# Gated attention and gated linear recurrence block with RMS norms and projections

A Trainium2 kernel in raw Bass, and a series of changes to it. Each change is traced through the code, then its result is given.

The sync engine streams weight blocks into a ring of four `raw` slots; per projection step the scalar engine rounds one half-slot into `w_hi`, the vector engine stores the remainder in `w_lo`, and the tensor engine accumulates three partial products into the two halves of `acc`. The counters `w_landed`, `hi_ready`, `lo_ready` and `pe_done` order this ring. Between the steps, `hgrn_side` and `attn_side` do the work of one head, cut into pieces by step number, on the tensor, scalar and vector engines; its PSUM lies in `lev` (two banks), `mis` and `outp` (one bank each). Most pieces wait on a counter that the producing piece raises, often with a threshold formed by `hd(1)` or a multiple of the head index. Later loops gate and merge the two branches, project the result, add the residual and apply the final norm.

## The inputs

The reference program's inputs, by name, type and shape:

~~~text
x: float32 [1, 256, 4096]
norm_gain: float32 [1, 4096]
w_in: float32 [1, 4096, 21504]
attn_sinks: float32 [1, 16]
lb_logits: float32 [2, 2048]
hgrn_norm_gain: float32 [1, 2048]
w_up_attn: float32 [1, 2048, 4096]
w_up_hgrn: float32 [1, 2048, 4096]
w_out: float32 [1, 4096, 4096]
final_norm_gain: float32 [4096]
~~~

## The kernel

This version passes the check below. Parts that the changes do not touch are left out, as marked.

~~~python
from contextlib import ExitStack
import concourse.bass as bass
from concourse import mybir
P = 128
F32 = mybir.dt.float32
F32R = mybir.dt.float32r
ALU = mybir.AluOpType
ACT = mybir.ActivationFunctionType
AX_X = mybir.AxisListType.X
SEQ = 256
TT = SEQ // P
D = 4096
KT = D // P
HD = 128
HEADS = 16
KVH = 4
GH = 4
GROUPS = HEADS // GH
CHUNK = 64
CHUNKS = SEQ // CHUNK
BLK = GH * HD
WID = HEADS * HD
UT = WID // P
NB = D // BLK
EPS = 1e-6
SCALE = float(HD) ** -0.5
C_QA, C_KA, C_VA, C_ZA = 0, WID, WID + KVH * HD, WID + 2 * KVH * HD
C_QB = C_ZA + WID
C_FB, C_IB, C_ZB = C_QB + WID, C_QB + 2 * WID, C_QB + 3 * WID
C_GA = C_ZB + WID
C_GB = C_GA + D
HALVES = [CHUNK // 2 >> i for i in range(6)]
NL = len(HALVES)
L_G, L_END = NL, NL + 1
T_LEV = 0
T_AM = T_LEV + (NL + 1) * P
T_SCAN = T_AM + P + SEQ
T_ID = T_SCAN + SEQ
T_MEAN = T_ID + P
T_ALL = T_MEAN + P
RING = 4
N_HG = GROUPS * 4 * KT
N_KV = N_HG + 2 * KT
N_AT = N_KV + GROUPS * 2 * KT
N_GATE = 2 * KT + 2 * UT
N_MERGE = N_AT + NB * N_GATE
Y_AT = [0, 2] + [GH * (j - 1) for j in range(2, NB)]
def count(base, per=0, it=0):
    def c(k=0, unit=1):
        if isinstance(it, int):
            return (base + per * it + k) // unit
        assert per % unit == 0
        return it * (per // unit) + (base + k) // unit
    return c
def build(nc, x, norm_gain, w_in, attn_sinks, lb_logits, hgrn_norm_gain, w_up_attn, w_up_hgrn,
          w_out, final_norm_gain, tables, out):
    ctx = ExitStack()
    with ctx:
        def sb(name, shape, dt=F32):
            return ctx.enter_context(nc.sbuf_tensor(name, shape, dt))
        def sem(name):
            return ctx.enter_context(nc.semaphore(name))
# ... lines 63 to 81 left out
        def at(base, name, shape, dt=F32):
            n = 4
            for s in shape[1:]:
                n *= s
            return nc.alloc_sbuf_tensor_at(name, shape, dt, offset=base), base + n
# ... lines 87 to 127 left out
        acc = ctx.enter_context(nc.psum_tensor("acc", [P, 2, 2 * BLK], F32))
        lev = ctx.enter_context(nc.psum_tensor("lev", [P, 2 * 512], F32))
        mis = ctx.enter_context(nc.psum_tensor("mis", [P, 512], F32))
        outp = ctx.enter_context(nc.psum_tensor("outp", [P, 512], F32))
# ... lines 132 to 168 left out
        def level_scores(t, i):
            m = HALVES[i]
            return lev[:, t * 512 + i * CHUNK:t * 512 + (i + 1) * CHUNK].rearrange("p (c m) -> p c m", m=m)
        def late_half(ap, i):
            return ap.rearrange("p (c two m) -> p c two m", two=2, m=HALVES[i])[:, :, 1, :]
        def diag_scores(t):
            return lev[:, t * 512 + NL * CHUNK:t * 512 + NL * CHUNK + P]
        spots = [lev[:, 0:512], lev[:, 512:1024], mis[:, :], outp[:, :]]
        kv_spot = [mis[:, 0:HD], outp[:, SEQ:SEQ + HD], mis[:, HD:2 * HD]]
        def heads(slot):
            return proj[:, bass.ds(slot, 1), :].rearrange("p one (h t) -> p (one h) t", h=GH)
        def flat(slot):
            return proj[:, bass.ds(slot, 1), :].rearrange("p one n -> p (one n)")
        def rows(slot):
            return proj[:, bass.ds(slot, 1), :].rearrange("p one (t n) -> p (one t) n", t=TT)
        block = ctx.enter_context(nc.Block())
        @block.sync
        def _(sp):
            for t in range(TT):
# ... lines 188 to 190 left out
                if t == 0:
                    sp.dma_start(vrow[0:32, :], norm_gain.rearrange("a (c p) -> (a c) p", p=P)).then_inc(vec_in, 16)
                    sp.dma_start(vrow[32:64, :], lb_logits.rearrange("a (c p) -> (a c) p", p=P)).then_inc(vec_in, 16)
                    sp.dma_start(vrow[64:80, :], hgrn_norm_gain.rearrange("a (c p) -> (a c) p", p=P)).then_inc(vec_in, 16)
                    sp.dma_start(sink[:, :], attn_sinks.broadcast_to([P, HEADS])).then_inc(sink_in, 16)
                    sp.dma_start(tab[:, T_ID:], tables[:, T_ID:]).then_inc(ident_in, 16)
            def load_steps(n, w, col, steps, first=0):
                with sp.Fori(0, steps // (2 * RING)) as c:
                    for r in range(RING):
                        sp.wait_ge(lo_ready, c * (2 * RING) + n(2 * r - 2 * RING + 2))
                        sp.dma_start(raw[:, r, :, :], w[:, bass.ds(c * (2 * RING) + (first + 2 * r), 2), bass.ds(col, BLK)]
                                     ).then_inc(w_landed[r], 16)
            def load_first(w, col):
                for r in range(RING):
                    sp.dma_start(raw[:, r, :, :], w[:, 2 * r:2 * r + 2, bass.ds(col, BLK)]).then_inc(w_landed[r], 16)
                sp.dma_start(tab[:, 0:T_ID], tables[:, 0:T_ID]).then_inc(tab_in, 16)
                with sp.Fori(1, KT // (2 * RING)) as c:
                    for r in range(RING):
                        sp.wait_ge(lo_ready, c * (2 * RING) + (2 * r - 2 * RING + 2))
                        sp.dma_start(raw[:, r, :, :], w[:, bass.ds(c * (2 * RING) + 2 * r, 2), bass.ds(col, BLK)]
                                     ).then_inc(w_landed[r], 16)
# ... lines 212 to 228 left out
            def load_tail(n, par):
                cols = bass.ds(n * BLK, BLK)
                sp.dma_start(xr[:, :, cols], x_rows[:, :, cols]).then_inc(xr_in[par], 16)
                sp.dma_start(fgain[:, cols], fgain_rows[:, cols]).then_inc(xr_in[par], 16)
# ... lines 233 to 250 left out
        def _(pe):
            def step_t(n, k, par, r_hi, r_lo, kt, last, free):
# ... lines 253 to 256 left out
                for c in range(GH):
# ... lines 258 to 261 left out
                    nc.tensor.matmul(o, w_hi[:, s, cols], r_lo[:, kt, :], start=False, stop=False)
                    m = nc.tensor.matmul(o, w_lo[:, s, cols], r_hi[:, kt, :], start=False, stop=last and c % 2 == 1)
                m.then_inc(pe_done, 1)
            def step_r(n, k, par, kt, last, free):
                s = k % RING
                if kt == 0 and free is not None:
                    pe.wait_ge(*free)
                pe.wait_ge(lo_ready, n(k + 1))
                for t in range(TT):
                    o = acc[:, par, t * BLK:(t + 1) * BLK]
                    tok = slice(t * P, (t + 1) * P)
                    nc.tensor.matmul(o, h_hi[:, kt, tok], w_hi[:, s, :], start=kt == 0, stop=False)
                    nc.tensor.matmul(o, h_lo[:, kt, tok], w_hi[:, s, :], start=False, stop=False)
                    m = nc.tensor.matmul(o, h_hi[:, kt, tok], w_lo[:, s, :], start=False, stop=last)
                m.then_inc(pe_done, 1)
            def levels(t):
                tok = slice(t * P, (t + 1) * P)
                for i, m in enumerate(HALVES):
                    late = decay[:, i, tok].rearrange("p (c two m) -> p c two m", two=2, m=m)[:, :, 1, :]
                    nc.tensor.matmul(level_scores(t, i), decay[:, i, tok], late, start=True, stop=True)
                return tok
            def hgrn_side(k, hd, slot, b):
                if k == 14:
                    pe.wait_ge(dec_mul, hd(1))
                    for t in range(TT):
                        m = nc.tensor.transpose(mis[:, t * P:(t + 1) * P], decay[:, L_END, t * P:(t + 1) * P], ident)
                    m.then_inc(kd_tr, 1)
                if k == 14 or k == 18:
                    t = (k - 14) // 4
                    tok = levels(t)
                    nc.tensor.matmul(diag_scores(t), kf[:, tok], heads(slot + 1)[:, b, tok],
                                     start=True, stop=True).then_inc(levels_done, 1)
                if k == 18:
                    pe.wait_ge(kd_copied, hd(1))
                    pe.wait_ge(iv_done, hd(1))
                    for c in range(CHUNKS - 1):
                        part = slice((c % 2) * CHUNK, (c % 2 + 1) * CHUNK)
                        m = nc.tensor.matmul(kv_spot[c], kd_t[part, c // 2, :], iv[part, c // 2, :],
                                             start=True, stop=True)
                    m.then_inc(kv_done, 1)
                if k == 22:
                    pe.wait_ge(att_done, hd(0) * 2 + 2)
                    pe.wait_ge(st_done[-1], hd(1))
                    for t in range(TT):
                        nc.tensor.matmul(outp[:, t * P:(t + 1) * P], iv[:, t, :], at_m[:, t, :], start=True, stop=False)
                        for c in range(max(1, 2 * t), 2 * t + 2):
                            cols = slice(c * CHUNK, (c + 1) * CHUNK)
                            m = nc.tensor.matmul(outp[:, cols], state[:, c - 1, :], qg[:, cols],
                                                 start=False, stop=c == 2 * t + 1)
                    m.then_inc(ho_done, 1)
                if k == 24:
                    pe.wait_ge(osq_done, hd(1))
                    nc.tensor.matmul(mis[:, 0:SEQ], tab[:, T_MEAN:T_MEAN + P], osq[:, :],
                                     start=True, stop=True).then_inc(mean_done, 1)
            def attn_side(k, hd, g):
                if k == 1:
                    pe.wait_ge(qvw_done, hd(1))
                    keys = k_att[:, bass.ds(g, 1), :].rearrange("p one t -> p (one t)")
                    nc.tensor.matmul(lev[:, 0:P], qw[:, 0:P], keys[:, 0:P], start=True, stop=True)
                    nc.tensor.matmul(lev[:, P:P + SEQ], qw[:, P:SEQ], keys, start=True, stop=True).then_inc(score_done, 1)
                if k == 8:
                    pe.wait_ge(p_norm, hd(1))
                    for i in range(3):
                        m = nc.tensor.transpose(mis[:, i * P:(i + 1) * P], s_sb[:, i * P:(i + 1) * P], ident)
                    m.then_inc(p_tr, 1)
                if k == 11:
                    pe.wait_ge(pt_copied, hd(1))
                    nc.tensor.matmul(outp[:, 0:P], vw[:, 0, :], p_t[:, 0, :], start=True, stop=True)
                    nc.tensor.matmul(outp[:, P:SEQ], vw[:, 0, :], p_t[:, 1, :], start=True, stop=False)
                    nc.tensor.matmul(outp[:, P:SEQ], vw[:, 1, :], p_t[:, 2, :], start=False, stop=True).then_inc(pv_done, 1)
            pe.wait_ge(vec_in, 48)
            pe.wait_ge(ident_in, 16)
            nc.tensor.transpose(outp[:, 0:80], vrow[0:80, :], ident[0:80, 0:80]).then_inc(vec_tr, 1)
            def input_pair(p):
                pe.wait_ge(x_scaled, p + 1)
# ... lines 337 to 342 left out
                for i in range(2):
                    for t in range(TT):
                        kt = 2 * p + i
                        m = nc.tensor.transpose(spots[p % 4][:, (i * TT + t) * P:(i * TT + t + 1) * P],
                                                x_in[:, t, kt * P:(kt + 1) * P], ident)
                m.then_inc(x_tr, 1)
            def hgrn_group(n, g, hd, slot, side):
                before = [(i_copied, g), (silu_done, g * 2), (sig_f_done, g + 1), (silu_done, g * 2 + 1)]
                for b in range(4):
                    free = before[b] if side or b >= 2 else None
                    for k in range(KT):
# ... lines 354 to 360 left out
                        if side:
                            hgrn_side(k, lambda i, b=b: hd(b + i), slot, b)
                        elif b == 0 and k % 2 == 0 and k // 2 + 3 < KT // 2:
                            input_pair(k // 2 + 3)
# ... lines 365 to 381 left out
            def attn_blocks(n, hd, g):
                before = [(qa_copied, g + 1), (silu_done, g + (2 * GROUPS + 1))]
                for b in range(2):
                    for k in range(KT):
                        kk = b * KT + k
                        step_t(n, kk, b % 2, h_hi, h_lo, k, k == KT - 1, before[b])
                        attn_side(k % 16, lambda i, u=kk // 16: hd(u + i), g)
# ... lines 389 to 406 left out
            def project(n, before, first):
                for b in range(2):
                    for k in range(KT):
                        if first and b == 0 and k % GH == 0:
                            pe.wait_ge(y_lo_done, k // GH + 1)
                        step_r(n, b * KT + k, b, k, k == KT - 1, before[b])
# ... lines 413 to 416 left out
        def _(act):
            def round_step(n, k, fresh=False):
                if k % 2 == 0:
                    act.wait_ge(w_landed[(k // 2) % RING], (n(k, 2 * RING) + 1) * 16)
                if not (fresh and k < RING):
                    act.wait_ge(pe_done, n(k - RING + 1))
                nc.scalar.activation(w_hi[:, k % RING, :], raw[:, (k // 2) % RING, k % 2, :], ACT.Copy).then_inc(hi_ready, 1)
            def silu(dst, par, n_end):
                act.wait_ge(pe_done, n_end)
                nc.scalar.activation(dst, acc[:, par, :], ACT.Silu).then_inc(silu_done, 1)
            def hgrn_epilogue(b, par, n_end, slot):
                if b == 2:
                    act.wait_ge(pe_done, n_end)
                    nc.scalar.activation(flat(slot + 2), acc[:, par, :], ACT.Copy).then_inc(i_copied, 1)
                elif b == 0:
                    act.wait_ge(pe_done, n_end)
                    nc.scalar.activation(flat(slot), acc[:, par, :], ACT.Sigmoid).then_inc(sig_f_done, 1)
                else:
                    silu(flat(slot + b), par, n_end)
            def hgrn_side(k, hd, g1, slot, b):
                if k == 11:
                    if b == 0:
                        act.wait_ge(i_copied, g1)
                    nc.scalar.activation(iv[:, :, :], rows(slot + 2)[:, :, b * HD:(b + 1) * HD], ACT.Copy).then_inc(iv_done, 1)
                if k == 2:
                    act.wait_ge(fg_done, hd(1))
                    nc.scalar.activation(gl[:, :], fg[:, :], ACT.Ln).then_inc(ln_done, 1)
                if k in (7, 9):
                    act.wait_ge(dec_args, hd(1))
                    part = decay[:, (k - 7) * 2:(k - 7) * 2 + 4, :]
                    nc.scalar.activation(part, part, ACT.Exp).then_inc(dec_done, 1)
                if k == 16:
                    act.wait_ge(kd_tr, hd(1))
                    nc.scalar.activation(kd_t[:, :, :], mis[:, 0:TT * P].rearrange("p (t d) -> p t d", t=TT), ACT.Copy
                                         ).then_inc(kd_copied, 1)
                if k == 24:
                    act.wait_ge(ho_done, hd(1))
                    nc.scalar.activation(osq[:, :], outp[:, 0:SEQ], ACT.Square).then_inc(osq_done, 1)
                if k == 26:
                    act.wait_ge(mean_done, hd(1))
                    nc.scalar.activation(rs[:, :], mis[:, 0:SEQ], ACT.Sqrt, bias=eps_t[:, :]).then_inc(root_done, 1)
                if k == 31:
                    act.wait_ge(bb2_done, hd(1))
                    nc.scalar.activation(b_hi[:, bass.ds(hd(0), 1), :].rearrange("p one t -> p (one t)"), bb2[:, :], ACT.Copy
                                         ).then_inc(b_hi_done, 1)
            def attn_side(k, hd, g):
                if k == 5:
                    act.wait_ge(negm_done, hd(1))
                    cuts = (slice(0, P), slice(P, P + SEQ))
                    for t in range(TT):
                        nc.scalar.activation(s_sb[:, cuts[t]], s_sb[:, cuts[t]], ACT.Exp, bias=negm[:, t:t + 1],
                                             accum_out=rowsum[:, t:t + 1])
                    nc.scalar.activation(esink[:, 0:TT], negm[:, 0:TT], ACT.Exp, bias=sink[:, bass.ds(hd(0), 1)]).then_inc(p_exp, 1)
                if k == 10:
                    act.wait_ge(p_tr, hd(1))
                    nc.scalar.activation(p_t[:, :, :], mis[:, 0:3 * P].rearrange("p (i t) -> p i t", i=3), ACT.Copy).then_inc(pt_copied, 1)
                if k == 14:
                    act.wait_ge(aa_done, hd(1))
                    nc.scalar.activation(a_hi[:, bass.ds(hd(0), 1), :].rearrange("p one t -> p (one t)"), aa[:, :], ACT.Copy
                                         ).then_inc(a_hi_done, 1)
            def attn_load(k, hd, g, qslot, b):
                if k == 0:
                    act.wait_ge(qa_copied, g + 1)
                    act.wait_ge(kv_copied, 2)
                    nc.scalar.activation(qw[:, :], heads(qslot)[:, b, :], ACT.Copy, scale=SCALE)
                    nc.scalar.activation(vw[:, :, :], v_att[:, :, bass.ds(g * HD, HD)], ACT.Copy).then_inc(qvw_done, 1)
            act.wait_ge(sink_in, 16)
            act.wait_ge(eps_set, 1)
            nc.scalar.activation(small[:, 0:1], eps_t[:, :], ACT.Sqrt)
            for i in range(4):
                t, half = i // 2, i % 2
# ... lines 488 to 491 left out
                nc.scalar.activation(sq_x[:, 0:width], x_in[:, t, half * (D // 2):half * (D // 2) + width], ACT.Square,
                                     accum_out=small[:, 10 + 3 * t + half:11 + 3 * t + half]).then_inc(xsq, 1)
            act.wait_ge(xs_sum, 1)
            nc.scalar.activation(small[:, 6:8], small[:, 4:6], ACT.Sqrt, scale=1.0 / D, bias=eps_t[:, :]).then_inc(xs_root, 1)
            act.wait_ge(xs_rs, 1)
            for p in range(3):
                cols = slice(2 * p * P, 2 * (p + 1) * P)
                nc.scalar.activation(x_in[:, 1, cols], x_in[:, 1, cols], ACT.Copy, scale=small[:, 9:10]).then_inc(x_scaled_1, 1)
            act.wait_ge(vec_ready, 1)
            def input_pair(p):
                act.wait_ge(x_tr, p + 1)
                for i in range(2):
                    kt = 2 * p + i
                    m = nc.scalar.activation(h_hi[:, kt, :], spots[p % 4][:, i * SEQ:(i + 1) * SEQ], ACT.Copy, scale=vec[:, kt:kt + 1])
                m.then_inc(h_hi_done, 1)
            round_step(count(0), 0, fresh=True)
            round_step(count(0), 1, fresh=True)
            input_pair(0)
            def hgrn_group(n, hd, g, slot, prev_slot, side, first=False):
                for b in range(4):
                    for k in range(KT):
# ... lines 513 to 581 left out
            def project(n, first, a):
                for b in range(2):
                    for k in range(KT):
                        if first and b == 0 and k in Y_AT:
                            j = Y_AT.index(k)
                            act.wait_ge(y_done, j + 1)
                            nc.scalar.activation(h_hi[:, j * GH:(j + 1) * GH, :], heads(j), ACT.Copy).then_inc(y_hi_done, 1)
                        round_step(n, b * KT + k)
                        if k == 6 and not (first and b == 0):
                            squares(a(b - 1))
            def squares(i):
                for t in range(TT):
                    act.wait_ge(res_done, i * 2 + (t + 1))
                    m = nc.scalar.activation(sq_o[:, :], xr[:, t, bass.ds(i * BLK, BLK)], ACT.Square,
                                             accum_out=ssq[:, t, bass.ds(i, 1)])
                    m.then_inc(rsq_done, 1)
                    act.wait_ge(rsq_done, i * 2 + (t + 1))
            project(count(N_MERGE), True, count(0))
            with act.Fori(1, NB // 2) as m:
                project(count(N_MERGE, 2 * KT, m), False, count(0, 2, m))
            nc.scalar.activation(small[:, 6:7], eps_t[:, :], ACT.Sqrt)
            squares(NB - 1)
            act.wait_ge(fs_sum, 1)
            nc.scalar.activation(small[:, 2:4], small[:, 0:2], ACT.Sqrt, scale=1.0 / D, bias=eps_t[:, :]).then_inc(fs_root, 1)
            act.wait_ge(fs_rs, 1)
            act.wait_ge(gained, NB)
            for i in range(4):
                cols = slice(i * (D // 4), (i + 1) * (D // 4))
                nc.scalar.activation(xr[:, 1, cols], xr[:, 1, cols], ACT.Copy, scale=small[:, 5:6]).then_inc(fin_s, 1)
        @block.vector
        def _(dve):
            def rest_step(n, k):
                dve.wait_ge(hi_ready, n(k + 1))
                nc.vector.tensor_tensor(w_lo[:, k % RING, :], raw[:, (k // 2) % RING, k % 2, :],
                                        w_hi[:, k % RING, :].bitcast(F32), ALU.subtract).then_inc(lo_ready, 1)
            def hgrn_side(k, hd, f_count, z_count, slot, b):
                if k == 0:
                    dve.wait_ge(sig_f_done, f_count)
                    dve.wait_ge(lb_ready, 2)
                    f = heads(slot)[:, b, :]
                    nc.vector.tensor_scalar(fg[:, :], f, oml[:, bass.ds(hd(0), 1)], lb[:, bass.ds(hd(0), 1)], ALU.mult, ALU.add).then_inc(fg_done, 1)
                    dve.wait_ge(fg_done, hd(1))
                    nc.vector.tensor_scalar(kf[:, :], fg[:, :], -1.0, 1.0, ALU.mult, ALU.add).then_inc(kf_done, 1)
                if k == 3:
                    dve.wait_ge(ln_done, hd(1))
                    nc.vector.tensor_tensor_scan(g_view, tab[:, T_SCAN:T_SCAN + SEQ], gl[:, :], 0.0, ALU.mult, ALU.add).then_inc(g_done, 1)
                if k in (4, 5, 6):
                    if k == 4:
# ... lines 630 to 642 left out
                if k in (10, 11, 12, 13):
                    qh = heads(slot + 1)[:, b, :]
                    if k in (10, 12):
                        dve.wait_ge(dec_done, hd(0) * 2 + (k - 8) // 2)
                    if k == 10:
                        dve.wait_ge(kf_done, hd(1))
                        dve.wait_ge(silu_done, z_count - 1)
                    for i in (() if k == 13 else (2 * (k - 10), 2 * (k - 10) + 1)):
                        m = HALVES[i]
                        dv = decay[:, i, :].rearrange("p (c two m) -> p c two m", two=2, m=m)
                        kv = kf[:, :].rearrange("p (c two m) -> p c two m", two=2, m=m)
                        qv = qh.rearrange("p (c two m) -> p c two m", two=2, m=m)
                        nc.vector.tensor_tensor(dv[:, :, 0, :], dv[:, :, 0, :], kv[:, :, 0, :], ALU.mult)
                        nc.vector.tensor_tensor(dv[:, :, 1, :], dv[:, :, 1, :], qv[:, :, 1, :], ALU.mult)
                    if k == 13:
                        nc.vector.tensor_tensor(qg[:, :], g_view, qh, ALU.mult)
                        nc.vector.tensor_tensor(decay[:, L_END, :], decay[:, L_END, :], kf[:, :], ALU.mult).then_inc(dec_mul, 1)
                if k in (16, 20):
                    t = (k - 16) // 4
                    dve.wait_ge(levels_done, hd(0) * 2 + (t + 1))
                    for i in range(NL):
                        own = late_half(tab[:, T_LEV + i * P:T_LEV + (i + 1) * P], i)
                        nc.vector.tensor_tensor(late_half(lev_m[:, i, :], i), level_scores(t, i), own, ALU.mult)
                    nc.vector.tensor_tensor(lev_m[:, NL, :], diag_scores(t), tab[:, T_LEV + NL * P:T_LEV + (NL + 1) * P],
                                            ALU.mult).then_inc(masked, 1)
                if k in (17, 21):
                    t = (k - 17) // 4
                    dve.wait_ge(masked, hd(0) * 2 + (t + 1))
                    nc.vector.tensor_reduce(at_m[:, t, :], lev_m[:, :, :].rearrange("p l t -> p t l"), AX_X, ALU.add).then_inc(att_done, 1)
                if k == 21:
                    dve.wait_ge(kv_done, hd(1))
                    nc.vector.tensor_copy(state[:, 0, :], kv_spot[0]).then_inc(st_done[0], 1)
                    for c in range(1, CHUNKS - 1):
                        dve.wait_ge(st_done[c - 1], hd(1))
                        end = g_view[:, c * CHUNK + CHUNK - 1:c * CHUNK + CHUNK]
                        nc.vector.scalar_tensor_tensor(state[:, c, :], state[:, c - 1, :], end, kv_spot[c],
                                                       ALU.mult, ALU.add).then_inc(st_done[c], 1)
                if k == 25:
                    dve.wait_ge(osq_done, hd(1))
                    dve.wait_ge(silu_done, z_count)
                    nc.vector.scalar_tensor_tensor(bb1[:, :], outp[:, 0:SEQ], vec[:, bass.ds(hd(64), 1)], heads(slot + 3)[:, b, :],
                                                   ALU.mult, ALU.mult).then_inc(bb1_done, 1)
                if k in (27, 28):
                    dve.wait_ge(root_done, hd(1))
                    tok = slice((k - 27) * P, (k - 26) * P)
                    nc.vector.reciprocal(rs[:, tok], rs[:, tok]).then_inc(rs_done, 1)
                if k == 29:
                    dve.wait_ge(rs_done, hd(0) * 2 + 2)
                    dve.wait_ge(bb1_done, hd(1))
                    nc.vector.tensor_tensor(bb2[:, :], bb1[:, :], rs[:, :], ALU.mult).then_inc(bb2_done, 1)
                if k == 31:
                    dve.wait_ge(b_hi_done, hd(1))
                    hi = b_hi[:, bass.ds(hd(0), 1), :].rearrange("p one t -> p (one t)").bitcast(F32)
                    nc.vector.tensor_tensor(b_lo[:, bass.ds(hd(0), 1), :].rearrange("p one t -> p (one t)"), bb2[:, :], hi,
                                            ALU.subtract).then_inc(b_lo_done, 1)
            def attn_side(k, hd, z_count, zslot, b):
                cuts = (slice(0, P), slice(P, P + SEQ))
                if k == 3:
                    dve.wait_ge(score_done, hd(1))
                    nc.vector.tensor_tensor(s_sb[:, :], lev[:, 0:P + SEQ], tab[:, T_AM:T_AM + P + SEQ], ALU.add).then_inc(s_masked, 1)
                if k == 4:
                    dve.wait_ge(s_masked, hd(1))
                    nc.vector.reduce_max(mx[:, 0:1], s_sb[:, cuts[0]], AX_X)
                    nc.vector.reduce_max(mx[:, 1:2], s_sb[:, cuts[1]], AX_X).then_inc(mx_done, 1)
                    dve.wait_ge(mx_done, hd(1))
                    nc.vector.tensor_scalar(negm[:, 0:TT], mx[:, 0:TT], sink[:, bass.ds(hd(0), 1)], -1.0, ALU.max, ALU.mult
                                            ).then_inc(negm_done, 1)
                if k == 6:
                    dve.wait_ge(p_exp, hd(1))
                    nc.vector.tensor_tensor(den[:, 0:TT], rowsum[:, 0:TT], esink[:, 0:TT], ALU.add).then_inc(den_done, 1)
                    dve.wait_ge(den_done, hd(1))
                    nc.vector.reciprocal(rden[:, 0:TT], den[:, 0:TT]).then_inc(rden_done, 1)
                if k == 7:
                    dve.wait_ge(rden_done, hd(1))
                    nc.vector.tensor_scalar(s_sb[:, cuts[0]], s_sb[:, cuts[0]], rden[:, 0:1], None, ALU.mult)
                    nc.vector.tensor_scalar(s_sb[:, cuts[1]], s_sb[:, cuts[1]], rden[:, 1:2], None, ALU.mult).then_inc(p_norm, 1)
                if k == 13:
                    dve.wait_ge(pv_done, hd(1))
                    dve.wait_ge(silu_done, z_count)
                    nc.vector.tensor_tensor(aa[:, :], outp[:, 0:SEQ], heads(zslot)[:, b, :], ALU.mult).then_inc(aa_done, 1)
                if k == 15:
                    dve.wait_ge(a_hi_done, hd(1))
                    hi = a_hi[:, bass.ds(hd(0), 1), :].rearrange("p one t -> p (one t)").bitcast(F32)
                    nc.vector.tensor_tensor(a_lo[:, bass.ds(hd(0), 1), :].rearrange("p one t -> p (one t)"), aa[:, :], hi,
                                            ALU.subtract).then_inc(a_lo_done, 1)
            nc.vector.memset(eps_t[:, :], EPS).then_inc(eps_set, 1)
            dve.wait_ge(vec_tr, 1)
            nc.vector.tensor_copy(vec[:, :], outp[:, 0:80]).then_inc(vec_ready, 1)
            for t in range(TT):
                dve.wait_ge(x_landed[2 * t + 1], 16)
                last = x_in[:, t, 3 * (D // 4):D]
                if t:
                    dve.wait_ge(xsq_v, 1)
                nc.vector.scalar_tensor_tensor(sq_v[:, :], last, 1.0, last, ALU.mult, ALU.mult,
                                               accum_out=small[:, 12 + 3 * t:13 + 3 * t]).then_inc(xsq_v, 1)
            dve.wait_ge(xsq, 4)
            dve.wait_ge(xsq_v, 2)
            nc.vector.tensor_reduce(small[:, 4:6], small[:, 10:16].rearrange("p (t part) -> p t part", part=3), AX_X, ALU.add
                                    ).then_inc(xs_sum, 1)
            dve.wait_ge(xs_root, 1)
            nc.vector.reciprocal(small[:, 8:10], small[:, 6:8]).then_inc(xs_rs, 1)
            dve.wait_ge(xs_rs, 1)
            def scale_pair(p):
                cols = slice(2 * p * P, 2 * (p + 1) * P)
                for t in range(1 if p < 3 else TT):
                    m = nc.vector.tensor_scalar(x_in[:, t, cols], x_in[:, t, cols], small[:, 8 + t:9 + t], None, ALU.mult)
                m.then_inc(x_scaled, 1)
            def input_pair(p):
                dve.wait_ge(h_hi_done, p + 1)
                for i in range(2):
                    kt = 2 * p + i
                    m = nc.vector.scalar_tensor_tensor(h_lo[:, kt, :], spots[p % 4][:, i * SEQ:(i + 1) * SEQ], vec[:, kt:kt + 1],
                                                       h_hi[:, kt, :].bitcast(F32), ALU.mult, ALU.subtract)
                m.then_inc(h_lo_done, 1)
            for p in range(3):
# ... lines 758 to 762 left out
            def lower_bound(k):
                if k == 1:
                    dve.wait_ge(sink_in, 16)
                    dve.wait_ge(tab_in, 16)
                    l0, l1 = vec[:, 32:48], vec[:, 48:64]
                    nc.vector.tensor_tensor(lbw[:, 32:48], l0, l1, ALU.max).then_inc(lb_chain, 1)
                    dve.wait_ge(lb_chain, 1)
                    nc.vector.tensor_tensor(lbw[:, 0:16], l0, lbw[:, 32:48], ALU.subtract)
                    nc.vector.tensor_tensor(lbw[:, 16:32], l1, lbw[:, 32:48], ALU.subtract).then_inc(lb_chain, 1)
                if k == 8:
                    dve.wait_ge(lb_exp, 1)
                    nc.vector.tensor_tensor(lbw[:, 48:64], lbw[:, 0:16], lbw[:, 16:32], ALU.add).then_inc(lb_chain, 1)
                    dve.wait_ge(lb_chain, 3)
                    nc.vector.reciprocal(lbw[:, 64:80], lbw[:, 48:64]).then_inc(lb_chain, 1)
                    dve.wait_ge(lb_chain, 4)
                    nc.vector.tensor_tensor(lb[:, :], lbw[:, 0:16], lbw[:, 64:80], ALU.mult).then_inc(lb_ready, 1)
                    dve.wait_ge(lb_ready, 1)
                    nc.vector.tensor_scalar(oml[:, :], lb[:, :], -1.0, 1.0, ALU.mult, ALU.add).then_inc(lb_ready, 1)
            def hgrn_group(n, hd, g, prev_slot, side):
                for b in range(4):
# ... lines 783 to 816 left out
            def merge(n, j, side):
                for k in range(N_GATE):
                    rest_step(n, k)
                    if side and k < 2 * KT:
                        zs = ((GROUPS - 1) % 2) * 2 + 1
                        attn_side(k % 16, lambda i: (GROUPS - 1) * GH + k // 16 + i, 3 * GROUPS, zs, k // 16)
                    if k == 3 and not side:
                        add_b(j - 1, n(0))
                    if k == 2 * KT + UT + 3:
                        dve.wait_ge(pe_done, n(2 * KT + UT))
                        dve.wait_ge(sig_a_done, j + 1)
                        nc.vector.tensor_tensor(flat(j), flat(j), acc[:, 0, :], ALU.mult).then_inc(ya_done, 1)
            def add_b(j, n_end):
                dve.wait_ge(pe_done, n_end)
                dve.wait_ge(sig_b_done, j + 1)
                sb_flat = sig_b[:, :, :].rearrange("p h t -> p (h t)")
                nc.vector.tensor_tensor(sb_flat, sb_flat, acc[:, 1, :], ALU.mult).then_inc(yb_part, 1)
                dve.wait_ge(yb_part, j + 1)
                dve.wait_ge(ya_done, j + 1)
                nc.vector.tensor_tensor(flat(j), flat(j), sb_flat, ALU.add).then_inc(y_done, 1)
# ... lines 837 to 839 left out
            def residual(i, par, n_end):
                dve.wait_ge(pe_done, n_end)
                cols = bass.ds(i * BLK, BLK)
                for t in range(TT):
                    nc.vector.tensor_tensor(xr[:, t, cols], xr[:, t, cols], acc[:, par, t * BLK:(t + 1) * BLK], ALU.add
                                            ).then_inc(res_done, 1)
            def apply_gain(i):
                dve.wait_ge(rsq_done, i * 2 + 2)
                cols = bass.ds(i * BLK, BLK)
                gv = fgain[:, cols].unsqueeze(1).broadcast_to([P, TT, BLK])
                nc.vector.tensor_tensor(xr[:, :, cols], xr[:, :, cols], gv, ALU.mult).then_inc(gained, 1)
            def project(n, first, a):
                for b in range(2):
                    for k in range(KT):
                        if first and b == 0 and k in Y_AT:
                            j = Y_AT.index(k)
                            dve.wait_ge(y_hi_done, j + 1)
                            nc.vector.tensor_tensor(h_lo[:, j * GH:(j + 1) * GH, :], heads(j),
                                                    h_hi[:, j * GH:(j + 1) * GH, :].bitcast(F32), ALU.subtract).then_inc(y_lo_done, 1)
                        rest_step(n, b * KT + k)
                        if first and b == 0 and k == 3:
                            add_b(NB - 1, N_MERGE)
                        if not (first and b == 0):
                            if k == 3:
                                dve.wait_ge(xr_in[(b - 1) % 2], (a(b - 1, 2) + 1) * 32)
                                residual(a(b - 1), (b - 1) % 2, n(b * KT))
                            if k == 9:
                                apply_gain(a(b - 1))
# ... lines 868 to 872 left out
            dve.wait_ge(rsq_done, 2 * NB)
            nc.vector.tensor_reduce(small[:, 0:2], ssq[:, :, :], AX_X, ALU.add).then_inc(fs_sum, 1)
            apply_gain(NB - 1)
            dve.wait_ge(fs_root, 1)
            nc.vector.reciprocal(small[:, 4:6], small[:, 2:4]).then_inc(fs_rs, 1)
            dve.wait_ge(gained, NB)
            dve.wait_ge(fs_rs, 1)
            for i in range(4):
                cols = slice(i * (D // 4), (i + 1) * (D // 4))
                nc.vector.tensor_scalar(xr[:, 0, cols], xr[:, 0, cols], small[:, 4:5], None, ALU.mult).then_inc(fin_v, 1)
_INS = ["x", "norm_gain", "w_in", "attn_sinks", "lb_logits", "hgrn_norm_gain", "w_up_attn", "w_up_hgrn",
        "w_out", "final_norm_gain"]
# ... lines 885 to 902 left out
def kernel(**inputs):
# ... lines 904 to 909 left out
    for name in _INS:
        a = _np.ascontiguousarray(inputs[name])
        arrays[f"in_{name}_dram"] = a
        args.append(nc.dram_tensor(f"in_{name}_dram", a.shape, _mybir.dt.from_np(a.dtype), kind="ExternalInput").ap())
    arrays["tables_dram"] = constant_tables(_np)
    args.append(nc.dram_tensor("tables_dram", (P, T_ALL), _mybir.dt.float32, kind="ExternalInput").ap())
    args.append(nc.dram_tensor("out_0_dram", (1, SEQ, D), _mybir.dt.float32, kind="ExternalOutput").ap())
# ... lines 917 to 920 left out
~~~

## The check

Each version is built for the chip and then run in the instruction-level simulator with its race detector on. The run must end, and the outputs must be finite and agree with the reference within bounds. A version can fail by a data race (a PSUM bank conflict among them), a semaphore race, a deadlock, NaN or inf, wrong values, a read of memory that it has not written, or a refusal by the build. The simulator fills memory that was never written with NaN and refuses most reads of bytes that still belong to an earlier tile.

## Change 1, to the kernel above

~~~diff
--- before.py
+++ after.py
@@ -311,7 +311,7 @@
                     m.then_inc(ho_done, 1)
                 if k == 24:
                     pe.wait_ge(osq_done, hd(1))
-                    nc.tensor.matmul(mis[:, 0:SEQ], tab[:, T_MEAN:T_MEAN + P], osq[:, :],
+                    nc.tensor.matmul(outp[:, SEQ:2 * SEQ], tab[:, T_MEAN:T_MEAN + P], osq[:, :],
                                      start=True, stop=True).then_inc(mean_done, 1)
             def attn_side(k, hd, g):
                 if k == 1:
@@ -454,7 +454,7 @@
                     nc.scalar.activation(osq[:, :], outp[:, 0:SEQ], ACT.Square).then_inc(osq_done, 1)
                 if k == 26:
                     act.wait_ge(mean_done, hd(1))
-                    nc.scalar.activation(rs[:, :], mis[:, 0:SEQ], ACT.Sqrt, bias=eps_t[:, :]).then_inc(root_done, 1)
+                    nc.scalar.activation(rs[:, :], outp[:, SEQ:2 * SEQ], ACT.Sqrt, bias=eps_t[:, :]).then_inc(root_done, 1)
                 if k == 31:
                     act.wait_ge(bb2_done, hd(1))
                     nc.scalar.activation(b_hi[:, bass.ds(hd(0), 1), :].rearrange("p one t -> p (one t)"), bb2[:, :], ACT.Copy
@@ -677,19 +677,18 @@
                         end = g_view[:, c * CHUNK + CHUNK - 1:c * CHUNK + CHUNK]
                         nc.vector.scalar_tensor_tensor(state[:, c, :], state[:, c - 1, :], end, kv_spot[c],
                                                        ALU.mult, ALU.add).then_inc(st_done[c], 1)
-                if k == 25:
-                    dve.wait_ge(osq_done, hd(1))
-                    dve.wait_ge(silu_done, z_count)
-                    nc.vector.scalar_tensor_tensor(bb1[:, :], outp[:, 0:SEQ], vec[:, bass.ds(hd(64), 1)], heads(slot + 3)[:, b, :],
-                                                   ALU.mult, ALU.mult).then_inc(bb1_done, 1)
                 if k in (27, 28):
                     dve.wait_ge(root_done, hd(1))
                     tok = slice((k - 27) * P, (k - 26) * P)
                     nc.vector.reciprocal(rs[:, tok], rs[:, tok]).then_inc(rs_done, 1)
                 if k == 29:
                     dve.wait_ge(rs_done, hd(0) * 2 + 2)
+                    nc.vector.scalar_tensor_tensor(bb1[:, :], outp[:, 0:SEQ], vec[:, bass.ds(hd(64), 1)], rs[:, :],
+                                                   ALU.mult, ALU.mult).then_inc(bb1_done, 1)
+                if k == 30:
                     dve.wait_ge(bb1_done, hd(1))
-                    nc.vector.tensor_tensor(bb2[:, :], bb1[:, :], rs[:, :], ALU.mult).then_inc(bb2_done, 1)
+                    dve.wait_ge(silu_done, z_count)
+                    nc.vector.tensor_tensor(bb2[:, :], bb1[:, :], heads(slot + 3)[:, b, :], ALU.mult).then_inc(bb2_done, 1)
                 if k == 31:
                     dve.wait_ge(b_hi_done, hd(1))
                     hi = b_hi[:, bass.ds(hd(0), 1), :].rearrange("p one t -> p (one t)").bitcast(F32)
~~~

The mean matmul and the `Sqrt` that reads it move from `mis[:, 0:SEQ]` to `outp[:, SEQ:2 * SEQ]`, and `bb1` becomes `outp` times gain times `rs` at step 29, with the gate multiplied in at step 30. Two things are to be checked: whether `outp[:, 0:SEQ]` stays intact until `bb1` reads it, and whether every access to the `outp` bank is ordered against the mean matmul.

The matmuls at step 22 write `outp[:, 0:SEQ]` and raise `ho_done`. The mean matmul at step 24 fills the other 256 of the bank's 512 columns. Its `start=True` clears the written bits of the whole bank, but by the Trainium skill's PSUM page it clears bits and not data. The next head's first write to the bank, `kv_spot[1]` at step 18, stands behind the tensor engine's `dec_mul` wait at step 14. The vector engine raises `dec_mul` at that head's step 13, after its own wait on `bb1_done` at step 30. Where an attention head comes next, its first write to the bank is at its step 11, behind the tensor engine's wait at step 8 for `p_norm`, which is later vector work. The first half is therefore intact at step 29.

The vector reads of `kv_spot[1]` end before `st_done[-1]`, which step 22 awaits. `Square` reads the bank and raises `osq_done`, which the mean matmul awaits. `Sqrt` awaits `mean_done` and raises `root_done`; two reciprocals await that and add 2 to `rs_done`; step 29 waits for `hd(0) * 2 + 2`. Both other engines are done with the bank when `bb1` reads it. `bb1_done` rises once per head, so `hd(1)` at step 30 covers that write.

Verdict: it passes the check.

Result: the version passed the check.

## Change 2, to the kernel above

This one passes the check and is taken as given; a later change starts from it.

~~~diff
--- before.py
+++ after.py
@@ -678,7 +678,7 @@
                         nc.vector.scalar_tensor_tensor(state[:, c, :], state[:, c - 1, :], end, kv_spot[c],
                                                        ALU.mult, ALU.add).then_inc(st_done[c], 1)
                 if k == 25:
-                    dve.wait_ge(osq_done, hd(1))
+                    dve.wait_ge(ho_done, hd(1))
                     dve.wait_ge(silu_done, z_count)
                     nc.vector.scalar_tensor_tensor(bb1[:, :], outp[:, 0:SEQ], vec[:, bass.ds(hd(64), 1)], heads(slot + 3)[:, b, :],
                                                    ALU.mult, ALU.mult).then_inc(bb1_done, 1)
~~~

## Change 3, on top of change 2

~~~diff
--- before.py
+++ after.py
@@ -311,7 +311,7 @@
                     m.then_inc(ho_done, 1)
                 if k == 24:
                     pe.wait_ge(osq_done, hd(1))
-                    nc.tensor.matmul(mis[:, 0:SEQ], tab[:, T_MEAN:T_MEAN + P], osq[:, :],
+                    nc.tensor.matmul(outp[:, SEQ:2 * SEQ], tab[:, T_MEAN:T_MEAN + P], osq[:, :],
                                      start=True, stop=True).then_inc(mean_done, 1)
             def attn_side(k, hd, g):
                 if k == 1:
~~~

The mean matmul at step 24 now writes `outp[:, SEQ:2 * SEQ]` instead of `mis[:, 0:SEQ]`; no other line is edited. Two things are to be checked: whether the vector engine's `bb1` read of `outp[:, 0:SEQ]` is ordered against this matmul's write to the bank, and whether the range that the `Sqrt` into `rs` reads is the one this matmul fills.

`outp` holds 512 fp32 columns per partition, exactly one 2 KiB bank, so `outp[:, 0:SEQ]` and `outp[:, SEQ:2 * SEQ]` share it. The mean matmul waits for `osq_done`. The waits in front of `bb1` at step 25 are `ho_done`, raised at step 22, and `silu_done`, raised by a `Silu` that waits for the end of a projection block. Vector waits up to step 21 cannot cover the mean, because step 22 itself needs `st_done[-1]`, raised at the end of step 21. The rounding of step 25 waits for `pe_done` at `n(k - RING + 1)`, the end of step 21. Once `ho_done` is up, `Square` can finish and the mean matmul can write while `bb1` is reading. By the Trainium skill's PSUM page, two engines in one bank and quadrant collide even on disjoint columns, so this is a race on the chip too.

`Sqrt` still reads `mis[:, 0:SEQ]`, which holds `kv_spot[0]` and `kv_spot[2]` from step 18 and no mean. That second fault comes later: `Sqrt` stands at step 26 behind this matmul's `mean_done`.

Verdict: it fails with a data race.

Result: the version failed with a data race.

~~~text
PsumBankConflict: PSUM bank conflict (core 0): DVE READ(outp) and the earlier PE WRITE(outp) both use PSUM bank 7, partitions 0-31, and nothing orders them: the earlier instruction is PE instruction #1734 and engine DVE is only synchronized with PE instructions through #1709. Two engines may not access one 2048-byte PSUM bank within the same 32-partition quadrant at the same time, reads included and whether or not their bytes overlap (here partitions 0-127 on PE and 0-127 on DVE): the bank is one single-ported RAM per partition and the hardware does not arbitrate. On trn2 the NEFF runs to completion and NRT reports TRAINIUM_NC_ERROR_TYPE_PSUM_COLLISION (NRT_EXEC_COMPLETED_WITH_ERR, code 1004), a colliding read can return corrupted data and a colliding Activation or DVE write is mostly dropped; measured for every pairing of a PE write, an Activation read or write and a DVE read or write in one block, clean across quadrants and across banks. Order the two with a semaphore wait, or put them on different banks. (neuron-cc's scheduler fences such pairs, in a pass concourse does not run; Tile serializes the accesses to each PSUM bank.)
[cut]
~~~

## Change 4, on top of change 1

~~~diff
--- before.py
+++ after.py
@@ -311,7 +311,7 @@
                     m.then_inc(ho_done, 1)
                 if k == 24:
                     pe.wait_ge(osq_done, hd(1))
-                    nc.tensor.matmul(outp[:, SEQ:2 * SEQ], tab[:, T_MEAN:T_MEAN + P], osq[:, :],
+                    nc.tensor.matmul(mis[:, 0:SEQ], tab[:, T_MEAN:T_MEAN + P], osq[:, :],
                                      start=True, stop=True).then_inc(mean_done, 1)
             def attn_side(k, hd, g):
                 if k == 1:
@@ -454,7 +454,7 @@
                     nc.scalar.activation(osq[:, :], outp[:, 0:SEQ], ACT.Square).then_inc(osq_done, 1)
                 if k == 26:
                     act.wait_ge(mean_done, hd(1))
-                    nc.scalar.activation(rs[:, :], outp[:, SEQ:2 * SEQ], ACT.Sqrt, bias=eps_t[:, :]).then_inc(root_done, 1)
+                    nc.scalar.activation(rs[:, :], mis[:, 0:SEQ], ACT.Sqrt, bias=eps_t[:, :]).then_inc(root_done, 1)
                 if k == 31:
                     act.wait_ge(bb2_done, hd(1))
                     nc.scalar.activation(b_hi[:, bass.ds(hd(0), 1), :].rearrange("p one t -> p (one t)"), bb2[:, :], ACT.Copy
@@ -599,7 +599,6 @@
             project(count(N_MERGE), True, count(0))
             with act.Fori(1, NB // 2) as m:
                 project(count(N_MERGE, 2 * KT, m), False, count(0, 2, m))
-            nc.scalar.activation(small[:, 6:7], eps_t[:, :], ACT.Sqrt)
             squares(NB - 1)
             act.wait_ge(fs_sum, 1)
             nc.scalar.activation(small[:, 2:4], small[:, 0:2], ACT.Sqrt, scale=1.0 / D, bias=eps_t[:, :]).then_inc(fs_root, 1)
@@ -677,12 +676,11 @@
                         end = g_view[:, c * CHUNK + CHUNK - 1:c * CHUNK + CHUNK]
                         nc.vector.scalar_tensor_tensor(state[:, c, :], state[:, c - 1, :], end, kv_spot[c],
                                                        ALU.mult, ALU.add).then_inc(st_done[c], 1)
-                if k in (27, 28):
+                if k == 28:
                     dve.wait_ge(root_done, hd(1))
-                    tok = slice((k - 27) * P, (k - 26) * P)
-                    nc.vector.reciprocal(rs[:, tok], rs[:, tok]).then_inc(rs_done, 1)
+                    nc.vector.reciprocal(rs[:, :], rs[:, :]).then_inc(rs_done, 1)
                 if k == 29:
-                    dve.wait_ge(rs_done, hd(0) * 2 + 2)
+                    dve.wait_ge(rs_done, hd(1))
                     nc.vector.scalar_tensor_tensor(bb1[:, :], outp[:, 0:SEQ], vec[:, bass.ds(hd(64), 1)], rs[:, :],
                                                    ALU.mult, ALU.mult).then_inc(bb1_done, 1)
                 if k == 30:
@@ -724,6 +722,8 @@
                     hi = a_hi[:, bass.ds(hd(0), 1), :].rearrange("p one t -> p (one t)").bitcast(F32)
                     nc.vector.tensor_tensor(a_lo[:, bass.ds(hd(0), 1), :].rearrange("p one t -> p (one t)"), aa[:, :], hi,
                                             ALU.subtract).then_inc(a_lo_done, 1)
+            dve.wait_ge(sink_in, 16)
+            dve.wait_ge(tab_in, 16)
             nc.vector.memset(eps_t[:, :], EPS).then_inc(eps_set, 1)
             dve.wait_ge(vec_tr, 1)
             nc.vector.tensor_copy(vec[:, :], outp[:, 0:80]).then_inc(vec_ready, 1)
~~~

The mean returns to `mis[:, 0:SEQ]`, the two `rs` reciprocals become one with one `rs_done` increment per head, a late `Sqrt` into `small[:, 6:7]` goes, and the vector engine waits on `sink_in` and `tab_in` before setting `eps_t`. Two things are to be checked: whether `sink_in` and `tab_in` can complete before `eps_set` is raised, and whether the `rs_done` wait matches its increments for every head.

The sync engine issues the `sink` load, worth 16 on `sink_in`, in its opening loop at `t == 0`. The table load, worth 16 on `tab_in`, stands in `load_first` after four weight loads and before that function's first wait. That wait is on `lo_ready`, with the threshold 8 + (0 - 8 + 2) = 2, so `load_first` serves the first steps of the count. `lo_ready` comes from `rest_step`, while the two loads need no vector work. Both waits of 16 can be met, after which `memset` raises `eps_set` to the 1 that the scalar engine awaits.

At step 28 one reciprocal covers all 256 columns of `rs` after `root_done` and adds 1 to `rs_done`. Head h waits for `hd(1)`, that is h + 1, so `bb1` reads a finished `rs`. In `mis`, the vector reads of `kv_spot` end before `st_done[-1]`, awaited at step 22, and `Sqrt` reads the range just filled, after `mean_done`. The dropped `Sqrt` wrote `small[:, 6:7]`; the final norm uses columns 0 to 5.

Verdict: it passes the check.

Result: the version passed the check.
